# A change to a kernel

A Trainium2 kernel in raw Bass. Each change is traced through the code before it is run; then its result is given, and at the end why.

## The inputs

From the reference program:

~~~python
D_MODEL = 1024
BATCH = 1
SEQ = 256
DEPTH = 2
DEC_BATCH = 8
DEC_SEQ = 8
PAST_LEN = 2048
PAGE_SIZE = 128
N_A_LAYERS = DEPTH // 2
N_B_LAYERS = DEPTH - N_A_LAYERS
FFN_DIM = 2816
GDN_HEADS = 8
GDN_DK = 128
GDN_DV = 128
GDN_QK_DIM = GDN_HEADS * GDN_DK
GDN_V_DIM = GDN_HEADS * GDN_DV
GDN_CONV_DIM = 2 * GDN_QK_DIM + GDN_V_DIM
GDN_IN_DIM = GDN_CONV_DIM + GDN_V_DIM + 2 * GDN_HEADS
CONV_W = 4
GDN_CHUNK = 64
MLA_HEADS = 8
Q_LORA = 512
KV_LORA = 256
NOPE_DIM = 128
ROPE_DIM = 64
V_HEAD_DIM = 128
QK_HEAD_DIM = NOPE_DIM + ROPE_DIM
ROPE_THETA = 10000.0
Q_BLOCK = 128
EPS = 1e-6
kernel_name = "yoco_gdn_mla_macaron_decode_step"
~~~

The reference program's inputs, by name, type and shape:

~~~text
x_prompt: float32 [1, 256, 1024]
x_sample: float32 [8, 8, 1024]
state_gdn: float32 [1, 8, 8, 128, 128]
state_conv: float32 [1, 8, 3, 3072]
cache_ckv: float32 [160, 128, 256]
cache_kpe: float32 [160, 128, 64]
page_table: int32 [8, 16]
norm_pre: float32 [2, 3, 1024]
norm_post: float32 [2, 3, 1024]
ffn_in: float32 [2, 2, 1024, 5632]
ffn_out: float32 [2, 2, 2816, 1024]
gdn_w_in: float32 [1, 1024, 4112]
gdn_conv_w: float32 [1, 4, 3072]
gdn_dt_bias: float32 [1, 8]
gdn_a_log: float32 [1, 8]
gdn_norm: float32 [1, 128]
gdn_w_out: float32 [1, 1024, 1024]
mla_kvin_norm: float32 [1024]
mla_w_dkv: float32 [1024, 320]
mla_kv_norm: float32 [256]
mla_w_uk: float32 [256, 1024]
mla_w_uv: float32 [256, 1024]
mla_w_dq: float32 [1, 1024, 512]
mla_q_norm: float32 [1, 512]
mla_w_uq: float32 [1, 512, 1536]
mla_w_o: float32 [1, 1024, 1024]
~~~

## The kernel

This version passes the check below. Parts that the changes do not touch are left out, as marked.

~~~python
from contextlib import ExitStack
import numpy as np
import concourse.bass as bass
from concourse import mybir
from concourse.alu_op_type import AluOpType as ALU
ACT = mybir.ActivationFunctionType
AX = mybir.AxisListType
F32 = mybir.dt.float32
F32R = mybir.dt.float32r
I32 = mybir.dt.int32
P = 128
D_MODEL, SEQ, DEC_B, DEC_S = 1024, 256, 8, 8
FFN_DIM, HEADS, CONV_W = 2816, 8, 4
PAST, PAGE, KV_LORA, ROPE, NOPE, Q_LORA = 2048, 128, 256, 64, 128, 512
NSMP = DEC_B * DEC_S
TOK = SEQ + NSMP
KT = D_MODEL // P
HT = FFN_DIM // P
CHUNK = 16 * P
# ... lines 20 to 24 left out
PADW = SEQ + 3 + DEC_B * (DEC_S + 3)
CONVN = PADW - 3
# ... lines 27 to 36 left out
COFF, CW = {}, 0
# ... lines 38 to 83 left out
def build(nc, io):
    ctx = ExitStack()
    with ctx:
# ... lines 87 to 90 left out
        raw = [sb(f"raw{i}", [P, CHUNK]) for i in range(2)]
        w_hi = [sb(f"w_hi{i}", [P, CHUNK], F32R) for i in range(2)]
        w_lo = [sb(f"w_lo{i}", [P, CHUNK], F32R) for i in range(2)]
# ... lines 94 to 96 left out
        ones = sb("ones", [P, P])
        epsc = sb("epsc", [P, 1])
        onec = sb("onec", [P, 1])
# ... lines 100 to 103 left out
        sq = [sb(f"sq{i}", [P, TOK]) for i in range(2)]
# ... lines 105 to 130 left out
        AW = 27672
        arena = sb("arena", [P, AW], F32, s2)
# ... lines 133 to 140 left out
        psum = ctx.enter_context(nc.psum_tensor("psum", [P, 8, 512], F32))
        bank = [psum[:, i, :] for i in range(8)]
# ... lines 143 to 146 left out
        raw_landed = [sem(f"raw_landed{i}") for i in range(2)]
        hi_ready, lo_ready, chunk_done = sem("hi_ready"), sem("lo_ready"), sem("chunk_done")
# ... lines 149 to 165 left out
        def split_hi(act, c0, pair=0):
            if isinstance(pair, int) and c0 + 2 * pair >= NCHUNK:
                return
            act.wait_ge(raw_landed[c0 % 2], 16 * (c0 // 2 + 1) + 16 * pair)
            if c0 >= 2:
                act.wait_ge(chunk_done, c0 + 2 * pair - 1)
            act.activation(w_hi[c0 % 2][:, :], raw[c0 % 2][:, :], ACT.Copy).then_inc(hi_ready, 1)
        def split_lo(eng, c0, pair=0):
            if isinstance(pair, int) and c0 + 2 * pair >= NCHUNK:
                return
            eng.wait_ge(hi_ready, c0 + 2 * pair + 1)
            eng.wait_ge(lo_ready, c0 + 2 * pair)
            eng.tensor_tensor(w_lo[c0 % 2][:, :], raw[c0 % 2][:, :], w_hi[c0 % 2][:, :].bitcast(F32),
                              ALU.subtract).then_inc(lo_ready, 1)
# ... lines 180 to 275 left out
        def residual_dve(dve, s, pre=None, q=0, c1=None):
            def scale(m):
# ... lines 278 to 338 left out
        def keep_busy(pe, n, b, width=512):
            src = con[:, COFF["level"]:COFF["level"] + width] if width > P else ones[:, 0:width]
# ... lines 341 to 435 left out
        def ffn_dve(dve, f):
            c = BASE[f"ffn{f}"]
            def tile(i, c0, t, pair=0):
# ... lines 439 to 446 left out
                one = lambda a: a[:, bass.ds(t, 1), :].rearrange("p a t -> p (a t)")
# ... lines 448 to 465 left out
        G = 4
        NG = HEADS // G
        GT = G * TOK
        A_Q = H2
        qkvz = arena[:, A_Q:A_Q + 32 * TOK].rearrange("p (t n) -> p t n", t=32)
        A_PRE = A_Q + 32 * TOK
        pre = arena[:, A_PRE:A_PRE + 24 * PADW].rearrange("p (t n) -> p t n", t=24)
        A_HIST = A_PRE + 24 * PADW
        hist = arena[:, A_HIST:A_HIST + 24 * DEC_B * 3].rearrange("p (t b c) -> p t b c", t=24, b=DEC_B)
        A_CB = A_HIST + 24 * DEC_B * 3
        A_PACK = A_CB + 4 * CONVN
        pack = arena[:, A_PACK:A_PACK + 24 * 27].rearrange("p (t b c) -> p t b c", t=24, b=9)
        A_COL = A_PACK + 24 * 27
        cols = arena[:, A_COL:A_COL + 96].rearrange("p (k u h) -> p k u h", k=4, u=3)
        A_X = A_COL + 96
        assert A_X + GT <= AW
        B_OFF = [A_CB + i * CONVN for i in range(4)] + [A_HIST] + [A_X + i * CONVN for i in range(3)]
        assert A_HIST + CONVN <= A_CB and A_X + 3 * CONVN <= AW
        C_OFF, E_OFF = B_OFF[0:4], B_OFF[4:8]
        cb = [arena[:, o:o + CONVN] for o in C_OFF]
        eb = [arena[:, o:o + CONVN] for o in E_OFF]
        g_row, b_row = tmp[0][0:HEADS, :], tmp[1][0:HEADS, :]
        row = lambda n: y[0:HEADS, n, :]
        def at(off, n, parts=P):
            return arena[0:parts, off:off + n]
        gview = lambda off, n, parts=P: at(off, G * n, parts).rearrange("p (h n) -> p h n", h=G)
        HB = 64
        NS, SLOT0 = [G, G, G // 2], [0, G, 2 * G]
        NSLOT = sum(NS)
        A_DT = 0
        A_LTC = A_DT + 2 * G * P + 2 * HB
        A_LTO = A_LTC + NSLOT * HB
        A_LM = A_LTO + 2 * G * HB
        A_PM = A_LM + 2 * NSLOT * HB
        A_VN0 = A_PM + NSLOT * HB
        A_YS = A_VN0 + G * P
# ... lines 502 to 516 stand in the diff
            n = P if u < 2 else HB
            return at(off + u * G * P, NS[u] * n).rearrange("p (h n) -> p h n", h=NS[u])
        DT, QT = [unit(A_DT, u) for u in range(3)], [unit(A_QT, u) for u in range(3)]
        compact = lambda off: at(off, NSLOT * HB).rearrange("p (h n) -> p h n", h=NSLOT)
        of_unit = lambda a, u: a[:, SLOT0[u]:SLOT0[u] + NS[u], :]
        LTc, PM = compact(A_LTC), compact(A_PM)
        LM = [compact(A_LM + n * NSLOT * HB) for n in range(2)]
        LTo = at(A_LTO, 2 * G * HB).rearrange("p (h n) -> p h n", h=2 * G)
        QF = [gview(A_QF + u * G * P, P) for u in range(2)]
        xq_at = lambda u: A_XQ + 2 * SLOT0[u] * HB
# ... lines 527 to 531 left out
        KGX, QGX = [at(o, G * DEC_B * 32).rearrange("p (h b c) -> p h b c", h=G, b=DEC_B) for o in (A_KGX, A_QGX)]
        def diagonal(a):
            return bass.AP(a.tensor, a.offset, [list(a.ap[0]), list(a.ap[1]), [32 + DEC_S, 4], [1, DEC_S]])
        slots2 = lambda off: at(off, 2 * P).rearrange("p (h n) -> p h n", h=2)
        KDs, VN2, Rs, YS = slots2(A_KDS), slots2(A_VN2), slots2(A_RS), slots2(A_YS)
        VX = [at(A_DT + n * 4 * P, 4 * P).rearrange("p (b v) -> p b v", b=4) for n in range(2)]
        EGL = at(A_EGL, NG * G * 9).rearrange("p (g h c) -> p g h c", g=NG, h=G)
        S0 = at(A_S0, G * DEC_B * P).rearrange("p (h b v) -> p h b v", h=G, b=DEC_B)
# ... lines 540 to 547 stand in the diff
        VN0B, NW1B, S1B, Y0B, VN1B, Y1B, S2B = 5, 7, 5, 2, 6, 7, 6
        OSB = [[3, 1, 3, 1], [1, 3, 4, 0]]
        X_ORDER = [(0, 0), (0, 1), (0, 2), (1, 0), (1, 1), (1, 2), (2, 0), (2, 1), (2, 2), (3, 0), (3, 2), (3, 1),
# ... lines 551 to 554 left out
        LTQT = ["LT0a", "LT0b", "LT0o", "LT1a", "LT1b", "LT1o", "LTs", "QTs", "QT0", "QT1"]
        TK = ["KDs", "KD0", "KD1", "KB1"]
        E_PE = ["R", "VN2", "ysum", "yT", "off0", "off1", "VN0", "NW1", "S1", "y0", "VN1", "y1", "S2"]
        E_ACT = ["VB0", "VB1", "Rs", "VN2", "YS", "ys", "QF0b", "QF0a", "QF1b", "QF1a", "off0", "off1", "VN0", "NW1", "S1", "VN1"]
        E_DVE = ["X60", "X61", "y0", "y1"]
        def count(order, g, what):
            return len(order) * g + order.index(what) + 1
# ... lines 562 to 570 left out
        gate_act, gate_dve, cols_t, cols_ready = sem("gate_act"), sem("gate_dve"), sem("cols_t"), sem("cols_ready")
        pre_ready, conv_first, conv_step, conv_exp = sem("pre_ready"), sem("conv_first"), sem("conv_step"), sem("conv_exp")
        silu_step, sig_ready, qkv_ready, pad_ready = sem("silu_step"), sem("sig_ready"), sem("qkv_ready"), sem("pad_ready")
        QK0 = 8
        zr_ready, z_ready = sem("zr_ready"), sem("z_ready")
        packed, pack_out = sem("packed"), sem("pack_out")
        qk_sq, qk_summed, qk_r, factor_wide, qk_normed = sem("qk_sq"), sem("qk_summed"), sem("qk_r"), sem("factor_wide"), sem("qk_normed")
        gr_done, eg_ready, dt_diff, dt_exp, dt_ready = sem("gr_done"), sem("eg_ready"), sem("dt_diff"), sem("dt_exp"), sem("dt_ready")
        lkqk_done, ltqt_ready = sem("lkqk_done"), sem("ltqt_ready")
# ... lines 580 to 582 left out
        e_pe, e_act, e_dve = sem("e_pe"), sem("e_act"), sem("e_dve")
# ... lines 584 to 587 left out
        NIN = 16
        CI = BASE["qkvz"]
        NQK = 2 * HEADS
        conv_of = lambda i: 3 * (i // 4) + min(i % 4, 3)
        qk_of = lambda i: 2 * (i // 4) + min(i % 4, 2)
        is_conv, is_qk = (lambda i: 0 <= i < NIN and i % 4 < 3), (lambda i: 0 <= i < NIN and i % 4 < 2)
        in_tile = lambda i, n: 8 * (i % 4) + 2 * (i // 4) + n
        q_rsq = [ssum[:, :], r_post[:, :]]
        qsq = [sq[0][:, :], sq[1][:, :], r_post[:, :], ssum[:, :]]
        def wait_multiplied(eng, i):
            if i >= 0:
                if is_conv(i):
                    eng.wait_ge(qkv_ready, QK0 + 4 * (conv_of(i) + 1))
                else:
                    eng.wait_ge(z_ready, 2 * (i // 4 + 1))
        def gdn_in_pe(pe):
            src_hi, src_lo = (lambda k: h_hi[:, k, :]), (lambda k: h_lo[:, k, :])
            dense_pair(pe, BASE["gates"], [bank[5][:, 0:TOK]], [bank[0][:, 0:TOK], bank[1][:, 0:TOK]], KT, 1)
            def proj(i):
                if i >= 2:
                    if is_conv(i - 2):
                        pe.wait_ge(pre_ready, 4 * (conv_of(i - 2) + 1))
                    else:
                        pe.wait_ge(zr_ready, 2 * (i // 4))
# ... lines 612 to 629 stand in the diff
                    pe.wait_ge(con_landed, 32)
                    for k, r in enumerate([b_row, row(5), row(6), g_row]):
                        for p0, n, u in ((0, P, 0), (0, P, 1), (0, HB, 2), (HB, HB, 2)):
# ... lines 633 to 640 stand in the diff
                act.activation(b_row, row(0), ACT.Exp, scale=-1.0).then_inc(gate_act, 1)
                act.activation(row(1), row(1), ACT.Identity, bias=pp("dt", 0, HEADS)).then_inc(gate_act, 1)
                act.activation(lnv[0:HEADS, 0:1], pp("alog", 0, HEADS), ACT.Exp).then_inc(gate_act, 1)
            def gates_1():
                act.wait_ge(gate_dve, 3)
                act.activation(row(2), row(2), ACT.Exp, scale=-1.0).then_inc(gate_act, 1)
                act.wait_ge(gate_act, 4)
                act.activation(row(3), row(2), ACT.Ln, bias=onec[0:HEADS, :]).then_inc(gate_act, 1)
            def gates_2():
                act.wait_ge(gate_dve, 8)
                act.activation(row(5), g_row, ACT.Exp).then_inc(gate_act, 1)
                act.activation(row(7), row(7), ACT.Exp).then_inc(gate_act, 1)
            def first_tap(i):
                prev = [j for j in range(i % 2, i, 2) if is_conv(j)]
                if prev:
                    wait_multiplied(act, prev[-1])
                else:
                    act.wait_ge(qkv_ready, QK0)
                for n in range(2):
                    t = in_tile(i, n)
# ... lines 661 to 719 stand in the diff
                dve.wait_ge(chunk_done, BASE["gates"] + 1)
                dve.tensor_tensor(row(0), bank[5][0:HEADS, 0:TOK], r8, ALU.mult).then_inc(gate_copied, 1)
                dve.tensor_tensor(row(1), bank[5][32:32 + HEADS, 0:TOK], r8, ALU.mult).then_inc(gate_copied, 1)
            def gates_1():
                dve.wait_ge(gate_act, 2)
                dve.tensor_scalar(b_row, b_row, 1.0, None, ALU.add).then_inc(gate_dve, 1)
                dve.wait_ge(gate_dve, 1)
                dve.reciprocal(b_row, b_row).then_inc(gate_dve, 1)
                dve.scalar_tensor_tensor(out=row(2), in0=row(1), scalar=-1.0, in1=row(1), op0=ALU.mult, op1=ALU.max) \
                   .then_inc(gate_dve, 1)
            def to_last(t0, units, n):
                gv = g_row[:, t0:t0 + units * n].rearrange("p (u n) -> p u n", u=units)
                ov = row(7)[:, t0:t0 + units * n].rearrange("p (u n) -> p u n", u=units)
                dve.tensor_tensor(ov, gv[:, :, n - 1:n].to_broadcast([HEADS, units, n]), gv, ALU.subtract) \
                   .then_inc(gate_dve, 1)
# ... lines 735 to 758 left out
            def front(i):
                dve.wait_ge(chunk_done, CI + i + 1)
                for n in range(2):
                    b, t = bank[2 * (i % 2) + n], in_tile(i, n)
                    if is_conv(i):
                        one = pre[:, t, :]
                        dve.tensor_tensor(one[:, 3:3 + SEQ], b[:, 0:SEQ], r_pre[:, 0:SEQ], ALU.mult).then_inc(pre_ready, 1)
                        dve.tensor_tensor(one[:, 3 + SEQ:].rearrange("p (b c) -> p b c", b=DEC_B)[:, :, 3:],
                                          b[:, SEQ:TOK].rearrange("p (b c) -> p b c", b=DEC_B),
                                          r_pre[:, SEQ:TOK].rearrange("p (b c) -> p b c", b=DEC_B), ALU.mult) \
                           .then_inc(pre_ready, 1)
                    else:
                        dve.tensor_tensor(qkvz[:, t, :], b[:, 0:TOK], r_pre[:, :], ALU.mult).then_inc(zr_ready, 1)
            def taps(i):
                c = conv_of(i)
                for w in range(1, CONV_W):
                    for n in range(2):
                        t = in_tile(i, n)
                        if w == 1:
                            dve.wait_ge(conv_first, 2 * c + n + 1)
                        else:
                            dve.wait_ge(conv_step, 6 * c + 2 * (w - 2) + n + 1)
# ... lines 781 to 808 stand in the diff
            dve.tensor_copy(pv[:, :, :, 0:3], hist).then_inc(qkv_ready, QK0 // 2)
# ... lines 810 to 831 stand in the diff
            pv = pre[:, :, 3 + SEQ:PADW].rearrange("p t (b c) -> p t b c", b=DEC_B)
# ... lines 833 to 843 stand in the diff
            return [(n, f) for n in range(NS[u]) for f in range(2)]
        def unit_tok(t, u):
            return qkvz[:, t, UT[u][0]:UT[u][0] + UT[u][1]]
        def level_x(u, n, f):
            return bank[LB[u]][hb(f), n * HB:n * HB + HB]
        def level_e(u, n, f):
            return bank[LB[u]][hb(f), (NS[u] + n) * HB:(NS[u] + n) * HB + HB]
        def core_pe_first(pe, g):
# ... lines 852 to 858 stand in the diff
            for i in range(G):
                pick = ident[0:HEADS, G * g + i:G * g + i + 1].to_broadcast([HEADS, P])
                pe.matmul(bank[GB[i]][:, 0:TOK], pick, g_row, start=True, stop=True).then_inc(gr_done, 1)
# ... lines 862 to 867 stand in the diff
                for i in range(G):
                    h = G * g + i
# ... lines 870 to 872 left out
        def states_pe(pe, g, lv, spot):
            what, s = S0_AT.get((lv, spot), (None, 0))
            if what is None:
# ... lines 876 to 882 stand in the diff
                    pe.wait_ge(s1_landed, 16 * (g + 1))
            else:
                pe.wait_ge(qg_ready, 5 * g + 4)
                pe.wait_ge(ltqt_ready, count(LTQT, g, "QT1"))
            b = bank[KSB if what == "keys" else QSB]
            outs = [b[32 * c:32 * c + 32, s * P:s * P + P] for c in range(4)]
            if what == "keys":
                for c in range(4):
                    t0 = SEQ + 32 * (c % 2)
                    pe.matmul(outs[c], qkvz[:, 2 * HEADS + G * g + 2 * (c // 2) + s, t0:t0 + 32],
                              cc("negid", P), start=(s == 0), stop=False, skip_group_check=True)
            for n in range(4):
                for c in range(4):
                    i, smp = 2 * (c // 2) + s, 4 * (c % 2) + n
# ... lines 897 to 910 left out
        def samples_out_pe(pe, g):
            pe.wait_ge(e_act, count(E_ACT, g, "VN2"))
# ... lines 913 to 917 left out
        def samples_turned_pe(pe, g):
            pe.wait_ge(e_act, count(E_ACT, g, "YS"))
            for s in range(2):
                for f in range(2):
                    last = pe.matmul(bank[YTB[f]][:, s * HB:s * HB + HB], YS[hb(f), s, :], ident[hb(f), hb(f)],
                                     start=True, stop=True)
            last.then_inc(e_pe, 1)
        def updates_pe(pe, g, s):
# ... lines 926 to 933 stand in the diff
                last = pe.matmul(bank[SUB[r]][:, :], KDs[32 * r:32 * r + 32, s, :], VX[s][32 * r:32 * r + 32, :, :],
                                 start=True, stop=True)
            last.then_inc(su_done, 1)
        def norm_sum_pe(pe, g, i):
            n = G * g + i
            pe.wait_ge(o_sq, n + 1)
            if g + 1 < NG:
                if i >= 2:
                    pe.wait_ge(qk_r, NQK + n - 1)
                else:
                    pe.wait_ge(e_act, count(E_ACT, g + 1, "VB1"))
            else:
                pe.wait_ge(s0_ready, NSU * NG)
            pe.matmul(bank[OSB[g][i]][:, 0:TOK], ones[:, :], qsq[i], start=True, stop=True).then_inc(qk_summed, 1)
        def core_pe(pe, g):
            if g > 0:
                core_pe_first(pe, g)
                pe.wait_ge(st_out, G * g)
# ... lines 952 to 958 stand in the diff
                pe.wait_ge(eg_ready, G * g + 1)
                pe.wait_ge(dt_diff, 12 * g + 9)
                for i in range(G):
                    h, s, f = G * g + i, i % 2, i // 2
                    k = unit_tok(HEADS + h, 2)
                    pe.matmul(bank[SSB][hb(f), s * HB:s * HB + HB], k, k, start=True, stop=True)
                    pe.matmul(bank[SSB][hb(f), (2 + s) * HB:(3 + s) * HB], k, unit_tok(h, 2), start=True, stop=True)
                    last = pe.matmul(bank[SSB][hb(f), (2 + s) * P:(3 + s) * P], k, ident, start=True, stop=True)
# ... lines 967 to 1013 left out
            for lv in range(1, NLEV):
# ... lines 1015 to 1027 left out
                    sample_values_pe(pe, g)
                if lv == 4:
                    updates_pe(pe, g, 0)
# ... lines 1031 to 1036 stand in the diff
            pe.wait_ge(e_act, count(E_ACT, g, "ys"))
            for u in range(2):
                pe.wait_ge(pq_ready, pq_at(g, NLEV - 1, u))
                for i in range(G):
                    pe.matmul(bank[X6B[u]][hb(1), i * HB:i * HB + HB], LTo[hb(0), G * u + i, :],
                              of_unit(PM, u)[hb(0), i, :], start=True, stop=True)
                e_of(u).then_inc(x_done, 1)
            updates_pe(pe, g, 1)
            for u in range(2):
                pe.wait_ge(e_dve, count(E_DVE, g, f"X6{u}"))
                pe.wait_ge(e_act, count(E_ACT, g, f"QF{u}a"))
# ... lines 1048 to 1094 left out
        def norm_root_act(act, g, i):
            n = G * g + i
            act.wait_ge(qk_summed, NQK + n + 1)
            act.activation(qsq[i], bank[OSB[g][i]][:, 0:TOK], ACT.Ln, scale=1 / P, bias=epsc[:, :]).then_inc(qk_r, 1)
            act.wait_ge(qk_r, NQK + n + 1)
            act.activation(qsq[i], qsq[i], ACT.Exp, scale=-0.5).then_inc(factor_wide, 1)
        def core_act_first(act, g):
            if g > 0:
                act.wait_ge(pad_ready, g)
                act.wait_ge(qg_ready, 5 * g)
            for i in range(G):
                act.wait_ge(gr_done, G * g + i + 1)
                act.activation(EG[:, i, :], bank[GB[i]][:, 0:TOK], ACT.Exp).then_inc(eg_ready, 1)
        def core_act(act, g):
            if g > 0:
                core_act_first(act, g)
# ... lines 1111 to 1116 stand in the diff
                   .then_inc(e_act, 1)
            def take(lv, u):
                act.wait_ge(x_done, x_at(g, lv, u))
                n = NS[u] * HB
                if lv == 1:
                    act.activation(XQ[u][:, 0:n], bank[LB[u]][:, 0:n], ACT.Copy).then_inc(x_taken, 1)
                elif (lv, u) == (3, 2):
                    act.activation(XQ[u][:, n:2 * n], bank[LB[u]][:, n:2 * n], ACT.Copy).then_inc(x_taken, 1)
                else:
                    act.activation(XQ[u], bank[LB[u]][:, 0:2 * n], ACT.Copy).then_inc(x_taken, 1)
            def squares(lo, hi):
                for i in range(lo, hi):
                    act.activation(qsq[i], y[:, G * (g - 1) + i, :], ACT.Square).then_inc(o_sq, 1)
            two = lambda b: bank[b][:, 0:2 * P].rearrange("p (h n) -> p h n", h=2)
            values(0)
            take(1, 0)
# ... lines 1133 to 1138 stand in the diff
            take(2, 0)
            take(2, 1)
            take(2, 2)
            act.wait_ge(e_pe, count(E_PE, g, "R"))
# ... lines 1143 to 1151 stand in the diff
            act.wait_ge(e_pe, count(E_PE, g, "VN2"))
# ... lines 1153 to 1170 stand in the diff
                    act.activation(QF[u][hb(f), :, hb(f)], heads(LB[u], HB, hb(f), G * HB), ACT.Copy).then_inc(e_act, 1)
            for u in range(2):
                act.wait_ge(e_pe, count(E_PE, g, f"off{u}"))
                act.activation(QF[u][hb(0), :, hb(1)], heads(LB[u], HB, hb(0)), ACT.Copy, scale=-1.0).then_inc(e_act, 1)
            act.wait_ge(e_pe, count(E_PE, g, "VN0"))
            act.activation(VN0, heads(VN0B), ACT.Copy).then_inc(e_act, 1)
            act.wait_ge(e_pe, count(E_PE, g, "NW1"))
            act.activation(NW1, heads(NW1B), ACT.Copy, scale=-1.0).then_inc(e_act, 1)
            act.wait_ge(e_pe, count(E_PE, g, "S1"))
            if g > 0:
                act.wait_ge(sp_out, 16 * g)
            act.activation(S1, heads(S1B), ACT.Copy).then_inc(e_act, 1)
            act.wait_ge(e_pe, count(E_PE, g, "VN1"))
            act.activation(VN1, heads(VN1B), ACT.Copy).then_inc(e_act, 1)
# ... lines 1185 to 1189 left out
        def core_dve_first(dve, g, units):
            if g == 0:
                dve.wait_ge(cols_ready, 3)
            for u in units:
                t0, n = UT[u]
                for i in range(G):
                    h = G * g + i
                    dve.wait_ge(eg_ready, h + 1)
                    if u < 2:
                        dve.scalar_tensor_tensor(out=DT[u][:, i, :], in0=bank[GB[i]][:, t0:t0 + n],
                                                 scalar=cols[:, 3, u, h:h + 1], in1=cc("mask_p", P),
                                                 op0=ALU.subtract, op1=ALU.min).then_inc(dt_diff, 1)
                    else:
                        p, s = hb(i // 2), i % 2
                        dve.scalar_tensor_tensor(out=DT[2][p, s, :], in0=bank[GB[i]][p, t0:t0 + n],
                                                 scalar=cols[p, 3, 2, 2 * g + s:2 * g + s + 1],
                                                 in1=con[p, COFF["mask_s"]:COFF["mask_s"] + HB],
                                                 op0=ALU.subtract, op1=ALU.min).then_inc(dt_diff, 1)
        def core_dve(dve, g):
            h0 = G * g
            qt, kt = qkvz[:, h0:h0 + G, :], qkvz[:, HEADS + h0:HEADS + h0 + G, :]
            def col(kind, u):
# ... lines 1212 to 1222 stand in the diff
                dve.tensor_tensor(DT[u], DT[u], col(0, u), ALU.mult).then_inc(dt_ready, 1)
                dve.wait_ge(dt_ready, 3 * g + u + 1)
            def keys(u):
                decays(u)
                dve.wait_ge(lkqk_done, 5 * g + 2 * u + 1)
                kk = heads(KKB[u])
                for f in range(2):
                    dve.tensor_tensor(of_unit(LTc, u)[hb(f), :, :], kk[hb(f), :, hb(f)], DT[u][hb(f), :, hb(f)],
                                      ALU.mult).then_inc(ltqt_ready, 1)
                dve.tensor_tensor(LTo[hb(0), G * u:G * u + G, :], kk[hb(0), :, hb(1)], DT[u][hb(0), :, hb(1)],
                                  ALU.mult).then_inc(ltqt_ready, 1)
            def queries(u):
                dve.wait_ge(lkqk_done, 5 * g + 2 * u + 2)
                dve.tensor_tensor(QT[u], heads(QKB[u]), DT[u], ALU.mult).then_inc(ltqt_ready, 1)
# ... lines 1237 to 1248 left out
            def gated(a, dst):
                for q in range(2):
                    t0 = SEQ + 32 * q
                    one = lambda v: v[:, :, t0:t0 + 32].rearrange("p h (b t) -> p h b t", b=4)
# ... lines 1253 to 1276 left out
            def states(s, rows):
                dve.wait_ge(su_done, 2 * g + s + 1)
                for r in rows:
                    i = 2 * (r // 2) + s
                    for n in range(4):
                        b = 4 * (r % 2) + n
                        one = S0[:, s0_of(i), b, :]
# ... lines 1284 to 1286 left out
            def gates_out(gn):
                for i in range(G):
                    h = G * gn + i
                    dve.scalar_tensor_tensor(out=qkvz[:, 24 + h, :], in0=y[:, h, :], scalar=pp("onorm", 0),
                                             in1=qkvz[:, 24 + h, :], op0=ALU.mult, op1=ALU.mult).then_inc(o_step, 1)
            def normed(gn, lo, hi):
                for i in range(lo, hi):
                    h = G * gn + i
                    dve.wait_ge(factor_wide, NQK + h + 1)
                    dve.wait_ge(o_step, 2 * G * gn + i + 1)
                    dve.tensor_tensor(y[:, h, :], qkvz[:, 24 + h, :], qsq[i], ALU.mult).then_inc(o_step, 1)
            def out_copy(b, t0, name):
                dve.wait_ge(e_pe, count(E_PE, g, name))
                dve.tensor_copy(y[:, h0:h0 + G, t0:t0 + P], heads(b)).then_inc(e_dve, 1)
# ... lines 1301 to 1306 stand in the diff
            level(0, 1)
            queries(0)
# ... lines 1309 to 1314 stand in the diff
            level(1, 1)
            keys_decayed(1)
            level(1, 2)
            keys_gated()
            level(2, 0)
            gated_queries()
            level(2, 1)
            dve.tensor_copy(EGL[:, g, :, :], EG[:, :, SEQ - 1:TOK:DEC_S]).then_inc(pad_ready, 1)
# ... lines 1323 to 1331 stand in the diff
            spread(1)
            if g > 0:
                normed(g - 1, 0, 2)
            states(0, (0, 1))
# ... lines 1336 to 1346 stand in the diff
            if g + 1 == NG:
                dve.wait_ge(e_dve, len(E_DVE) * NG)
                for i in range(G):
                    dve.tensor_tensor(qsq[i], y[:, h0 + i, :], y[:, h0 + i, :], ALU.mult).then_inc(o_sq, 1)
            dve.wait_ge(e_pe, count(E_PE, g, "S2"))
# ... lines 1352 to 1663 left out
        S_BANK, PS_BANK, PP_BANK, PO_BANK, T_BANK, V_BANK, C_BANK = 0, 2, 3, 3, 4, 5, (6, 7)
# ... lines 1665 to 1690 left out
        def p_exp_act(act, n):
            nk = (PU[n][1] + 1) * P
            act.wait_ge(ps_max, 2 * n + 2)
            act.activation(ps_[n % 4][:, 0:nk], ps_[n % 4][:, 0:nk], ACT.Exp, scale=SCALE,
                           bias=pst[:, 4 * n + 1:4 * n + 2], accum_out=pst[:, 4 * n + 2:4 * n + 3]).then_inc(ps_exp, 1)
# ... lines 1696 to 1708 left out
        def p_mask_dve(dve, n):
# ... lines 1710 to 1714 left out
            dst, src = ps_[n % 4], bank[PS_BANK]
# ... lines 1716 to 1751 left out
        def new_exp_act(act, p):
            act.wait_ge(n_stat, 3 * p + 3)
            act.activation(sn[:, p * NSMP:(p + 1) * NSMP], sn[:, p * NSMP:(p + 1) * NSMP], ACT.Exp, scale=SCALE,
                           bias=nst(1, p), accum_out=nst(2, p)).then_inc(n_exp, 1)
# ... lines 1756 to 1872 left out
        def attention_act(act):
            def numerators(i):
# ... lines 1875 to 1877 left out
                act.activation(pbuf[i % 2].rearrange("p (g f n) -> p f g n", g=QP, f=2), s_banks(), ACT.Exp, scale=SCALE,
                               bias=ust(i, 2), accum_out=ust(i, 3)) \
# ... lines 1880 to 2359 left out
~~~

## The check

Each version is built for the chip and then run in the instruction-level simulator with its race detector on. The run must end, and the outputs must be finite and agree with the reference within bounds. A version can fail by a data race, a semaphore race, a deadlock, NaN or inf, wrong values, a read of memory that it has not written, or a refusal by the build. The simulator fills memory that was never written with NaN and refuses most reads of bytes that still belong to an earlier tile.

## Change 1, to the kernel above

~~~diff
--- before.py
+++ after.py
@@ -502,15 +502,15 @@
         assert A_YS + 2 * P <= H2
         A_S0 = A_PRE
         A_QT = A_S0 + G * DEC_B * P
-        A_QF = A_QT + 2 * G * P + 2 * HB
-        A_XQ = A_QF + 2 * G * P
-        A_KDS = A_XQ + 2 * NSLOT * HB
+        A_KGX = A_QT + 2 * G * P + 2 * HB
+        A_QGX = A_KGX + G * DEC_B * 32
+        A_XQ = A_QGX + G * DEC_B * 32
+        A_QF = A_XQ + 2 * NSLOT * HB
+        A_KDS = A_QF + 2 * G * P
         A_VN2 = A_KDS + 2 * P
         A_VN1 = A_VN2 + 2 * P
         A_RS = A_VN1 + G * P
-        A_KGX = A_RS + 2 * P
-        A_QGX = A_KGX + G * DEC_B * 32
-        assert A_QGX + G * DEC_B * 32 <= A_COL and A_KGX >= B_OFF[4] + CONVN
+        assert A_XQ <= A_HIST and A_RS + 2 * P <= A_COL
         A_S1, A_NW1, A_EGL = A_X, A_X + G * P, A_X + 2 * G * P
         assert A_EGL + NG * G * 9 <= AW
         def unit(off, u):
@@ -540,8 +540,8 @@
         s0_of = lambda i: 2 * (i % 2) + i // 2
         S0_HALF = G * DEC_B * P // 2
         UT = [(0, P), (P, P), (SEQ, NSMP)]
-        GB = [4, 1, 3, 0]
-        KKB, QKB, KTB, VTB, SSB = [2, 6], [5, 7], [1, 0], [3, 1], 4
+        GB = [4, 1, 5, 0]
+        KKB, QKB, KTB, VTB, SSB = [2, 6], [3, 7], [1, 0], [5, 1], 4
         LB = [2, 6, 4]
         KSB, QSB, YTB, SUB, RB = 5, 7, [5, 7], [1, 3, 4, 0], 0
         X6B = [5, 7]
@@ -612,18 +612,10 @@
                 b = 2 * (i % 2)
                 dense_in(pe, CI + i, 0, 2, KT, [bank[b][:, 0:TOK], bank[b + 1][:, 0:TOK]], src_hi, src_lo) \
                     .then_inc(chunk_done, 1)
-            def square_sums(i):
-                for n in range(2):
-                    t = 2 * qk_of(i) + n
-                    pe.wait_ge(qk_sq, t + 1)
-                    if t >= 2:
-                        pe.wait_ge(qk_r, t - 1)
-                    pe.matmul(bank[6 + n][:, 0:TOK], ones[:, :], sq[n][:, :], start=True, stop=True).then_inc(qk_summed, 1)
-            for i in range(1, NIN + 2):
-                if i < NIN:
-                    proj(i)
+            for i in range(1, NIN):
+                proj(i)
                 if is_qk(i - 4):
-                    square_sums(i - 4)
+                    square_sums_pe(pe, i - 4, (6, 7))
                 if i == 6:
                     pe.wait_ge(gate_dve, 9)
                     pe.wait_ge(gate_act, 7)
@@ -633,8 +625,90 @@
                             last = pe.matmul(bank[5][p0:p0 + n, (k * 3 + u) * 8:(k * 3 + u) * 8 + 8],
                                              r[:, UT[u][0]:UT[u][0] + n], ident[0:HEADS, 0:HEADS], start=True, stop=True)
                     last.then_inc(cols_t, 1)
-                if i == NIN:
-                    core_pe_first(pe, 0)
+            core_pe_first(pe, 0)
+        def square_sums_pe(pe, i, banks):
+            for n in range(2):
+                t = 2 * qk_of(i) + n
+                pe.wait_ge(qk_sq, t + 1)
+                if t >= 2:
+                    pe.wait_ge(qk_r, t - 1)
+                pe.matmul(bank[banks[n]][:, 0:TOK], ones[:, :], sq[n][:, :], start=True, stop=True).then_inc(qk_summed, 1)
+        def sigmoid_act(act, i):
+            wait_multiplied(act, i - 2)
+            e = eb[2 * (i % 2):2 * (i % 2) + 2]
+            if not is_conv(i):
+                e = [a[:, 0:TOK] for a in e]
+            for n in range(2):
+                if is_conv(i):
+                    act.wait_ge(conv_step, 6 * conv_of(i) + 5 + n)
+                    src = cb[2 * (i % 2) + n]
+                else:
+                    act.wait_ge(zr_ready, 2 * (i // 4) + n + 1)
+                    src = qkvz[:, in_tile(i, n), :]
+                act.activation(e[n], src, ACT.Exp, scale=-1.0).then_inc(conv_exp, 1)
+            for n in range(2):
+                act.wait_ge(conv_exp, 2 * i + n + 1)
+                act.activation(e[n], e[n], ACT.Ln, bias=onec[:, :]).then_inc(silu_step, 1)
+            for n in range(2):
+                act.wait_ge(silu_step, 2 * i + n + 1)
+                act.activation(e[n], e[n], ACT.Exp, scale=-1.0).then_inc(sig_ready, 1)
+        def square_act(act, i):
+            for n in range(2):
+                t = 2 * qk_of(i) + n
+                act.wait_ge(qkv_ready, QK0 + 4 * conv_of(i) + 2 * (n + 1))
+                if t >= 2:
+                    act.wait_ge(qk_summed, t - 1)
+                act.activation(sq[n][:, :], qkvz[:, in_tile(i, n), :], ACT.Square).then_inc(qk_sq, 1)
+        def inverse_root_act(act, i, banks):
+            for n in range(2):
+                t = 2 * qk_of(i) + n
+                act.wait_ge(qk_summed, t + 1)
+                if t >= 2:
+                    act.wait_ge(qk_normed, t - 1)
+                act.activation(q_rsq[n], bank[banks[n]][:, 0:TOK], ACT.Ln, bias=epsc[:, :]).then_inc(qk_r, 1)
+            for n in range(2):
+                t = 2 * qk_of(i) + n
+                act.wait_ge(qk_r, t + 1)
+                act.activation(q_rsq[n], q_rsq[n], ACT.Exp, scale=-0.5).then_inc(factor_wide, 1)
+        def multiply_dve(dve, i):
+            for n in range(2):
+                dve.wait_ge(sig_ready, 2 * i + n + 1)
+                one = qkvz[:, in_tile(i, n), :]
+                if is_conv(i):
+                    c, e = C_OFF[2 * (i % 2) + n], E_OFF[2 * (i % 2) + n]
+                    dve.tensor_tensor(one[:, 0:SEQ], arena[:, c:c + SEQ], arena[:, e:e + SEQ], ALU.mult) \
+                       .then_inc(qkv_ready, 1)
+                    smp = lambda o: arena[:, o + SEQ + 3:o + SEQ + 3 + DEC_B * (DEC_S + 3)] \
+                        .rearrange("p (b c) -> p b c", b=DEC_B)[:, :, 0:DEC_S]
+                    dve.tensor_tensor(one[:, SEQ:TOK].rearrange("p (b c) -> p b c", b=DEC_B), smp(c), smp(e), ALU.mult) \
+                       .then_inc(qkv_ready, 1)
+                else:
+                    dve.wait_ge(zr_ready, 2 * (i // 4) + n + 1)
+                    dve.tensor_tensor(one, one, eb[2 * (i % 2) + n][:, 0:TOK], ALU.mult).then_inc(z_ready, 1)
+        def normalise_dve(dve, i):
+            for n in range(2):
+                one = qkvz[:, in_tile(i, n), :]
+                dve.wait_ge(factor_wide, 2 * qk_of(i) + n + 1)
+                dve.wait_ge(qkv_ready, QK0 + 4 * (conv_of(i) + 1))
+                dve.scalar_tensor_tensor(out=one, in0=one, scalar=P ** -0.5 if i % 4 == 0 else 1.0, in1=q_rsq[n],
+                                         op0=ALU.mult, op1=ALU.mult).then_inc(qk_normed, 1)
+        QUARTER = CHUNK // 4
+        def split_hi_part(act, c, q):
+            if q == 0:
+                act.wait_ge(raw_landed[c % 2], 16 * (c // 2 + 1))
+                act.wait_ge(chunk_done, c - 1)
+            n = slice(q * QUARTER, (q + 1) * QUARTER)
+            last = act.activation(w_hi[c % 2][:, n], raw[c % 2][:, n], ACT.Copy)
+            if q == 3:
+                last.then_inc(hi_ready, 1)
+        def split_lo_part(dve, c, q):
+            if q == 0:
+                dve.wait_ge(hi_ready, c + 1)
+                dve.wait_ge(lo_ready, c)
+            n = slice(q * QUARTER, (q + 1) * QUARTER)
+            last = dve.tensor_tensor(w_lo[c % 2][:, n], raw[c % 2][:, n], w_hi[c % 2][:, n].bitcast(F32), ALU.subtract)
+            if q == 3:
+                last.then_inc(lo_ready, 1)
         def gdn_in_act(act):
             def gates_0():
                 act.wait_ge(gate_copied, 2)
@@ -661,59 +735,20 @@
                     act.wait_ge(pre_ready, 4 * conv_of(i) + 2 * (n + 1))
                     act.activation(cb[2 * (i % 2) + n], pre[:, t, 0:CONVN], ACT.Identity,
                                    scale=pp("conv", CONV_W * t)).then_inc(conv_first, 1)
-            def sigmoid(i):
-                wait_multiplied(act, i - 2)
-                e = eb[2 * (i % 2):2 * (i % 2) + 2]
-                if not is_conv(i):
-                    e = [a[:, 0:TOK] for a in e]
-                for n in range(2):
-                    if is_conv(i):
-                        act.wait_ge(conv_step, 6 * conv_of(i) + 5 + n)
-                        src = cb[2 * (i % 2) + n]
-                    else:
-                        act.wait_ge(zr_ready, 2 * (i // 4) + n + 1)
-                        src = qkvz[:, in_tile(i, n), :]
-                    act.activation(e[n], src, ACT.Exp, scale=-1.0).then_inc(conv_exp, 1)
-                for n in range(2):
-                    act.wait_ge(conv_exp, 2 * i + n + 1)
-                    act.activation(e[n], e[n], ACT.Ln, bias=onec[:, :]).then_inc(silu_step, 1)
-                for n in range(2):
-                    act.wait_ge(silu_step, 2 * i + n + 1)
-                    act.activation(e[n], e[n], ACT.Exp, scale=-1.0).then_inc(sig_ready, 1)
-            def square(i):
-                for n in range(2):
-                    t = 2 * qk_of(i) + n
-                    act.wait_ge(qkv_ready, QK0 + 4 * conv_of(i) + 2 * (n + 1))
-                    if t >= 2:
-                        act.wait_ge(qk_summed, t - 1)
-                    act.activation(sq[n][:, :], qkvz[:, in_tile(i, n), :], ACT.Square).then_inc(qk_sq, 1)
-            def inverse_root(i):
-                for n in range(2):
-                    t = 2 * qk_of(i) + n
-                    act.wait_ge(qk_summed, t + 1)
-                    if t >= 2:
-                        act.wait_ge(qk_normed, t - 1)
-                    act.activation(q_rsq[n], bank[6 + n][:, 0:TOK], ACT.Ln, bias=epsc[:, :]).then_inc(qk_r, 1)
-                for n in range(2):
-                    t = 2 * qk_of(i) + n
-                    act.wait_ge(qk_r, t + 1)
-                    act.activation(q_rsq[n], q_rsq[n], ACT.Exp, scale=-0.5).then_inc(factor_wide, 1)
             split_hi(act, CI + 1)
-            for i in range(NIN + 3):
-                if i < NIN:
-                    split_hi(act, CI + i + 2)
-                    if is_conv(i):
-                        first_tap(i)
-                if 0 <= i - 1 < NIN:
-                    sigmoid(i - 1)
+            for i in range(NIN - 1):
+                split_hi(act, CI + i + 2)
+                if is_conv(i):
+                    first_tap(i)
+                if i >= 1:
+                    sigmoid_act(act, i - 1)
                 if is_qk(i - 2):
-                    square(i - 2)
+                    square_act(act, i - 2)
                 if is_qk(i - 4):
-                    inverse_root(i - 4)
+                    inverse_root_act(act, i - 4, (6, 7))
                 if i < 3:
                     (gates_0, gates_1, gates_2)[i]()
-                if i == NIN:
-                    core_act_first(act, 0)
+            core_act_first(act, 0)
         def gdn_in_dve(dve):
             r8 = r_pre[0:HEADS, :]
             def gates_0():
@@ -781,28 +816,6 @@
                         a = cb[2 * (i % 2) + n]
                         dve.scalar_tensor_tensor(out=a, in0=pre[:, t, w:w + CONVN], scalar=pp("conv", CONV_W * t + w),
                                                  in1=a, op0=ALU.mult, op1=ALU.add).then_inc(conv_step, 1)
-            def multiply(i):
-                for n in range(2):
-                    dve.wait_ge(sig_ready, 2 * i + n + 1)
-                    one = qkvz[:, in_tile(i, n), :]
-                    if is_conv(i):
-                        c, e = C_OFF[2 * (i % 2) + n], E_OFF[2 * (i % 2) + n]
-                        dve.tensor_tensor(one[:, 0:SEQ], arena[:, c:c + SEQ], arena[:, e:e + SEQ], ALU.mult) \
-                           .then_inc(qkv_ready, 1)
-                        smp = lambda o: arena[:, o + SEQ + 3:o + SEQ + 3 + DEC_B * (DEC_S + 3)] \
-                            .rearrange("p (b c) -> p b c", b=DEC_B)[:, :, 0:DEC_S]
-                        dve.tensor_tensor(one[:, SEQ:TOK].rearrange("p (b c) -> p b c", b=DEC_B), smp(c), smp(e), ALU.mult) \
-                           .then_inc(qkv_ready, 1)
-                    else:
-                        dve.wait_ge(zr_ready, 2 * (i // 4) + n + 1)
-                        dve.tensor_tensor(one, one, eb[2 * (i % 2) + n][:, 0:TOK], ALU.mult).then_inc(z_ready, 1)
-            def normalise(i):
-                for n in range(2):
-                    one = qkvz[:, in_tile(i, n), :]
-                    dve.wait_ge(factor_wide, 2 * qk_of(i) + n + 1)
-                    dve.wait_ge(qkv_ready, QK0 + 4 * (conv_of(i) + 1))
-                    dve.scalar_tensor_tensor(out=one, in0=one, scalar=P ** -0.5 if i % 4 == 0 else 1.0, in1=q_rsq[n],
-                                             op0=ALU.mult, op1=ALU.mult).then_inc(qk_normed, 1)
             dve.wait_ge(s0_landed, 16)
             dve.memset(pre[:, :, 0:3], 0.0).then_inc(qkv_ready, QK0 // 2)
             pv = pre[:, :, 3 + SEQ:PADW].rearrange("p t (b c) -> p t b c", b=DEC_B)
@@ -810,22 +823,21 @@
             dve.wait_ge(rpre_ready, 2)
             gates_0()
             split_lo(dve, CI + 1)
-            for i in range(NIN + 3):
-                if i < NIN:
-                    front(i)
-                    split_lo(dve, CI + i + 2)
-                if i == NIN + 1:
-                    core_dve_first(dve, 0, (0, 1))
+            for i in range(NIN - 1):
+                front(i)
+                split_lo(dve, CI + i + 2)
                 if is_qk(i - 5):
-                    normalise(i - 5)
+                    normalise_dve(dve, i - 5)
                 if is_conv(i):
                     taps(i)
-                if 0 <= i - 1 < NIN:
-                    multiply(i - 1)
+                if 1 <= i < NIN - 2:
+                    multiply_dve(dve, i - 1)
                 if i < 3:
                     (gates_1, gates_2, gates_3)[i]()
                 if i == 8:
                     gate_columns()
+            front(NIN - 1)
+            core_dve_first(dve, 0, (0, 1))
         def gdn_in_pool(pool):
             pool.wait_ge(pre_ready, 48)
             pool.tensor_copy(pack[:, :, 0, :], pre[:, :, SEQ:SEQ + 3]).then_inc(packed, 1)
@@ -833,11 +845,11 @@
             pool.tensor_copy(pack[:, :, 1:9, :], pv[:, :, :, DEC_S:DEC_S + 3]).then_inc(packed, 1)
             pool.wait_ge(packed, 2)
             pool.dma_start(io["conv_t"], arena[:, A_PACK:A_PACK + 24 * 27]).then_inc(pack_out, 16)
-            pool.wait_ge(qkv_ready, QK0 + 48)
+            pool.wait_ge(conv_step, 6 * 3 * HEADS // 2)
             pool.dma_start(at(A_S0, S0_HALF), io["s0"][0][:, 0:S0_HALF]).then_inc(s0_landed, 16)
             pool.dma_start(at(A_S0 + S0_HALF, S0_HALF), io["s0"][0][:, S0_HALF:]).then_inc(s1_landed, 16)
+            pool.memset(at(A_KGX, 2 * G * DEC_B * 32), 0.0).then_inc(packed, 1)
             pool.wait_ge(pack_out, 16)
-            pool.memset(at(A_KGX, 2 * G * DEC_B * 32), 0.0).then_inc(packed, 1)
         def hb(f):
             return slice(f * HB, f * HB + HB)
         def tiles_of(u):
@@ -852,7 +864,6 @@
             if g == 0:
                 pe.wait_ge(cols_ready, 3)
                 pe.wait_ge(pre_ready, 48)
-                pe.wait_ge(zr_ready, 8)
             else:
                 pe.wait_ge(s0_ready, NSU * g)
                 pe.wait_ge(e_act, count(E_ACT, g - 1, "S1"))
@@ -862,6 +873,8 @@
             pe.wait_ge(qk_normed, 2 * HEADS if g else HEADS)
             if g > 0:
                 pe.wait_ge(e_dve, count(E_DVE, g - 1, "y0"))
+            else:
+                pe.wait_ge(zr_ready, 8)
             products(pe, g, 0)
         def products(pe, g, u):
             for b, t in ((KKB[u], HEADS), (QKB[u], 0)):
@@ -876,7 +889,7 @@
                 return
             if what == "keys":
                 pe.wait_ge(qg_ready, 5 * g + 2)
-                pe.wait_ge(ltqt_ready, count(LTQT, g, "QT0"))
+                pe.wait_ge(e_act, count(E_ACT, g, "VB0"))
                 if s == 0:
                     pe.wait_ge(s0_landed, 16 * (g + 2))
                 else:
@@ -926,8 +939,7 @@
             pe.wait_ge(vx_ready, 2 * g + s + 1)
             if s == 0:
                 pe.wait_ge(e_act, count(E_ACT, g, "VB1"))
-                if g > 0:
-                    pe.wait_ge(qk_r, NQK + G * g)
+                pe.wait_ge(qk_r, NQK + G * g)
             else:
                 pe.wait_ge(s0_ready, NSU * g + NSU // 2)
             for r in range(4):
@@ -952,7 +964,7 @@
                 pe.wait_ge(e_dve, count(E_DVE, g - 1, "y1"))
                 pe.wait_ge(qkv_ready, QK0 + 48)
             else:
-                pe.wait_ge(qk_r, NQK)
+                pe.wait_ge(qk_r, NQK - 4)
                 pe.wait_ge(qkv_ready, QK0 + 24)
             products(pe, g, 1)
             def sample_products():
@@ -1031,6 +1043,11 @@
                 d_of(lv, 1)
                 if lv < 3:
                     d_of(lv, 2)
+                if g == 0 and lv in (2, 3):
+                    if lv == 2:
+                        pe.wait_ge(ltqt_ready, count(LTQT, g, "QT0"))
+                        pe.wait_ge(e_act, count(E_ACT, g, "VB1"))
+                    square_sums_pe(pe, NIN - 4 + lv - 2, (3, 1))
                 if g > 0 and lv in (2, 3):
                     for i in range(2):
                         norm_sum_pe(pe, g - 1, 2 * (lv - 2) + i)
@@ -1111,6 +1128,8 @@
             for u in range(3):
                 act.wait_ge(dt_diff, 12 * g + 4 * (u + 1))
                 act.activation(DT[u], DT[u], ACT.Exp).then_inc(dt_exp, 1)
+                if g == 0 and u == 0:
+                    sigmoid_act(act, NIN - 2)
             def values(u):
                 act.wait_ge(tk_done, 4 * g + 2 * u + 2)
                 act.activation(qkvz[:, 2 * HEADS + G * g:2 * HEADS + G * g + G, u * P:u * P + P], heads(VTB[u]), ACT.Copy) \
@@ -1133,6 +1152,8 @@
             take(1, 1)
             take(1, 2)
             values(1)
+            if g == 0:
+                sigmoid_act(act, NIN - 1)
             if g > 0:
                 act.wait_ge(e_dve, len(E_DVE) * g)
                 squares(0, 2)
@@ -1143,9 +1164,13 @@
             act.activation(Rs, two(KSB), ACT.Copy, scale=-1.0).then_inc(e_act, 1)
             if g > 0:
                 squares(2, 4)
+            else:
+                square_act(act, NIN - 3)
             take(3, 0)
             take(3, 2)
             take(3, 1)
+            if g == 0:
+                inverse_root_act(act, NIN - 4, (3, 1))
             if g > 0:
                 norm_root_act(act, g - 1, 0)
                 norm_root_act(act, g - 1, 1)
@@ -1153,18 +1178,27 @@
             act.activation(VN2, two(RB), ACT.Copy).then_inc(e_act, 1)
             take(4, 0)
             take(4, 1)
+            if g == 0:
+                split_hi_part(act, CI + NIN + 1, 0)
+                split_hi_part(act, CI + NIN + 1, 1)
             act.wait_ge(e_pe, count(E_PE, g, "ysum"))
             act.activation(YS, two(QSB), ACT.Copy).then_inc(e_act, 1)
+            if g == 0:
+                inverse_root_act(act, NIN - 3, (3, 1))
             if g > 0:
                 norm_root_act(act, g - 1, 2)
                 norm_root_act(act, g - 1, 3)
             take(5, 0)
+            if g == 0:
+                split_hi_part(act, CI + NIN + 1, 2)
             act.wait_ge(e_pe, count(E_PE, g, "yT"))
             for f in range(2):
                 last = act.activation(y[:, G * g + 2 * f:G * g + 2 * f + 2, SEQ:TOK],
                                       bank[YTB[f]][:, 0:2 * HB].rearrange("p (h n) -> p h n", h=2), ACT.Copy)
             last.then_inc(e_act, 1)
             take(5, 1)
+            if g == 0:
+                split_hi_part(act, CI + NIN + 1, 3)
             for u in range(2):
                 act.wait_ge(x_done, x_at(g, 6, u))
                 for f in (1, 0):
@@ -1212,11 +1246,7 @@
                 c = cols[:, kind, u, h0:h0 + G] if u < 2 else cols[:, kind, 2, 2 * g:2 * g + 2]
                 n = P if u < 2 or kind else HB
                 return c.unsqueeze(2).to_broadcast([P, NS[u], n])
-            if g == 0:
-                dve.wait_ge(packed, 3)
-                for u in range(2):
-                    dve.memset(QF[u][hb(1), :, hb(0)], 0.0).then_inc(gate_dve, 1)
-            else:
+            if g > 0:
                 core_dve_first(dve, g, (0, 1))
             def decays(u):
                 dve.wait_ge(dt_exp, 3 * g + u + 1)
@@ -1301,6 +1331,13 @@
             keys(0)
             core_dve_first(dve, g, (2,))
             keys(1)
+            if g == 0:
+                multiply_dve(dve, NIN - 3)
+                multiply_dve(dve, NIN - 2)
+                dve.wait_ge(packed, 2)
+                dve.wait_ge(qkv_ready, QK0 + 48)
+                for u in range(2):
+                    dve.memset(QF[u][hb(1), :, hb(0)], 0.0).then_inc(gate_dve, 1)
             level(0, 0)
             decays(2)
             samples()
@@ -1309,6 +1346,8 @@
             keys_decayed(0)
             level(0, 2)
             queries(1)
+            if g == 0:
+                dve.wait_ge(packed, 3)
             gated(kt, KGX)
             level(1, 0)
             gated(qt, QGX)
@@ -1323,9 +1362,13 @@
             level(2, 2)
             if g > 0:
                 gates_out(g - 1)
+            else:
+                multiply_dve(dve, NIN - 1)
             level(3, 0)
             level(3, 1)
             dve.wait_ge(pad_ready, g + 1)
+            if g == 0:
+                normalise_dve(dve, NIN - 4)
             level(4, 0)
             spread(0)
             level(4, 1)
@@ -1336,11 +1379,16 @@
             level(5, 0)
             states(0, (2, 3))
             level(5, 1)
+            if g == 0:
+                normalise_dve(dve, NIN - 3)
             for u in range(2):
                 dve.wait_ge(x_done, x_at(g, 6, u))
                 dve.tensor_copy(LTo[hb(1), G * u:G * u + G, :], heads(X6B[u], HB, hb(1))).then_inc(e_dve, 1)
             states(1, range(4))
             out_copy(Y0B, 0, "y0")
+            if g == 0:
+                for q in range(4):
+                    split_lo_part(dve, CI + NIN + 1, q)
             if g > 0:
                 normed(g - 1, 2, 4)
             out_copy(Y1B, P, "y1")
~~~

### Trace

1. Hunks in order.
   - Layout: KGX/QGX move below XQ; QF, KDS, VN2, VN1 and RS move up; new assert.
   - Banks: GB[2] 3→5, QKB[0] 5→3, VTB[0] 3→5.
   - PE input loop: stops at 15; `square_sums_pe` gets a bank argument.
   - Helpers are hoisted; `split_hi_part`/`split_lo_part` are new.
   - ACT and DVE input loops stop at i=14, with the tail moved into core g=0.
   - Pool: S0 loads wait on `conv_step`; the memset moves ahead of `wait_ge(pack_out, 16)`.
   - PE: `zr_ready` moves later; "keys" waits on VB0; `qk_r` limits change; square sums at lv 2 and 3.
   - ACT core: sigmoids 14 and 15, square 13, roots 12 and 13, quarter splits.
   - DVE core: multiplies 13 to 15, QF memset, normalises 12 and 13, quarter splits.

2. Layout in words relative to A_PRE. S0 0–4096, QT 4096–5248, KGX 5248–6272, QGX 6272–7296, XQ 7296–8576, QF 8576–9600, KDS 9600–9856, VN2 9856–10112, VN1 10112–10624, RS 10624–10880. HIST is 8328, CB 8904–10280, PACK 10280–10928, COL 10928, X 11024. Both assert terms hold (7296 ≤ 8328, 10880 ≤ 10928).

3. Does QF's memset hit live conv buffers? cb0/cb1 are 8904–9592 and eb0 is 8328–8672. `multiply_dve(dve, NIN - 2)` reads them, and `dve.wait_ge(qkv_ready, QK0 + 48)` = 56 is reached only when all 12 conv chunks have added 4. Closed there. XQ[2] (8320–8576) also meets eb0. `take(1, 2)` needs unit 2's keys, which `samples()` makes after this point on DVE.

4. KDS and VN2 lie over cb2/cb3, last read by multiply 13, which comes before level(0,0). S1 and NW1 over eb1–eb3: multiply 15 precedes level(3,0), and ACT writes S1 far later. EGL starts at A_X+1024; sigmoid 15 writes eb3 at A_X+688 to 1008. No contact.

5. Do the S0 loads start too early? Each conv chunk adds 6 to `conv_step`; 12 chunks give 72 = `6 * 3 * HEADS // 2`. All taps of `pre` are finished, and the pool's own copies are covered by `packed` 2. DVE writes QT after `dve.wait_ge(packed, 2)`. KGX waits on `packed` 3.

6. Bank swap. At g=0 proj(15) fills banks 2 and 3. The GB set 4,1,5,0 avoids both, bank 1 is covered by `pre_ready` 48, and bank 5 by `cols_ready` 3. `products(pe, g, 0)` writes 2 and 3 after `zr_ready` 8. At g=1 bank 5's last read is S1, and `count(E_ACT, g - 1, "S1")` is waited on before GB. KSB=5 follows VTB[0]=5, hence the VB0 wait.

7. Is bank 3 free for square sums and norm sums at lv 2? At g=0 the QT0 and VB1 waits cover banks 3 and 1. At g=1, lv 2, `norm_sum_pe` waits on `o_sq` and VB1, while DVE reads bank 3 in `queries(0)`. DVE runs `queries(0)` before level(1,1). The lines of `x_of` that wait on `pq_ready` are left out; the printed level-6 form waits on `pq_at`. No failure can be rested on this place.

8. Counts. Loop multiplies cover 0–12, squares up to 12, roots and normalises up to 9. So `qk_r` is 12 = NQK−4 when banks 6 and 7 are free, and `qk_normed` is 12. Root 12 needs `qk_normed` 11 and 12, which are met. Square 13 needs `qk_summed` 13 and 14 from the lv 2 sums, which need VB1, QT0, `qk_sq` 14 and `qk_r` 12, already waited for. The lv 3 sums need `qk_r` 13 and 14 from root 12, queued after take(3,1). Root 13 needs `qk_normed` 13 and 14 from normalise 12, before level(4,0).

9. Could `updates_pe(0)` deadlock on `qk_r` 16? Root 13 follows YS on ACT. At g=1 the same wait asks for 20, and `norm_root_act(…, 3)` also follows YS, so the PE order already supports that shape. Sigmoid 14 needs multiply 12; sigmoid 15 needs `qkv_ready` 52 from multiply 13. No cycle.

10. Quarter splits for c=CI+17: `chunk_done` c−1 frees the buffer of chunk c−2, and `hi_ready` c+1 follows quarter 3. ACT and DVE queues are strict FIFO, and the quarters touch disjoint columns. `lo_ready` c is already reached by CI+16. Counts agree with the removed full splits.

11. Now the pack store: `pool.dma_start(io["conv_t"], arena[:, A_PACK:A_PACK + 24 * 27])` reads 10280–10928. Who overwrites it? Before the change QGX stood at 9856–10880, and its memset came after `pool.wait_ge(pack_out, 16)`, so `packed` 3 also meant the store had finished. Now the memset raises `packed` to 3 before that wait. KGX/QGX no longer touch the pack, but RS (10624–10880) lies wholly inside it and VN1 (10112–10624) partly.

12. Is the Rs write ordered behind the store? ACT runs `act.wait_ge(e_pe, count(E_PE, g, "R"))` and then `act.activation(Rs, two(KSB), ...)`. R rests on PE "keys": `qg_ready`, VB0, and `s0_landed` 32. DVE's contribution holds `packed` 3, which no longer includes `pack_out`. `s0_landed` comes from a later pool DMA issued without a wait on the first. The only `pack_out` wait shown follows the memset, and nothing printed of this g=0 chain uses a pool event after it.

13. Could queue order close it? The Trainium skill's DMA page says that within one queue of one DMA engine a completed later descriptor implies an earlier one has finished reading. It also says nothing orders DMAs across the 16 engines, and gives the completion semaphore as the author's ordering. Both DMAs are issued from the pool, so real bytes are probably safe, but no semaphore edge is shown. How the race detector treats queue order is not shown. Part of the R chain is left out, though no consumer of `pack_out` other than the pool's own wait appears in the changed hunks.

14. Weighing. Counts, banks and deferred work are consistent. The one unclosed item is the ACT write of Rs (later VN1) against the `conv_t` store's read of the pack, opened by moving the memset ahead of the wait. It depends on no particular schedule for a happens-before detector. The forecast is a data race there; the main route to a pass is a detector that credits DMA queue order.

Verdict before the run: it fails with a data race (chance of passing: 40 in 100).

### Result

The version passed the check.

## Why change 1 passed

A near version failed with a data race:

~~~text
PsumBankConflict: PSUM bank conflict (core 0): PE WRITE(psum) and the earlier Activation READ(psum) both use PSUM bank 1, partitions 0-31, and nothing orders them: the earlier instruction is Activation instruction #387 and engine PE is only synchronized with Activation instructions through #381.
Prior Instruction I-3730 : ACT Activation wait:S[qk_normed]>=14 out=[dt.float32@r_post_set:[[320, 128], [1, 320]]] in=[dt.float32@psum_set+512:[[4096, 128], [1, 320]], dt.float32@epsc_set:[[1, 128], [1, 1]], 1, 0] func=ActivationFunctionType.Ln  update:S[qk_r]++1
[cut]
~~~

From that version to this one:

~~~diff
--- before.py
+++ after.py
@@ -940,6 +940,5 @@
             if s == 0:
                 pe.wait_ge(e_act, count(E_ACT, g, "VB1"))
-                if g > 0:
-                    pe.wait_ge(qk_r, NQK + G * g)
+                pe.wait_ge(qk_r, NQK + G * g)
             else:
                 pe.wait_ge(s0_ready, NSU * g + NSU // 2)
~~~

At g=0 the deferred square sums use banks (3, 1). `inverse_root_act(act, NIN - 3, (3, 1))` reads them with its `Ln` activations. For chunk 13, `qk_of` gives 7, so t is 14 and 15. The n=1 activation waits for `qk_normed` 14, reads bank 1, writes `r_post` and raises `qk_r` to 16.

At lv 4, `updates_pe(pe, g, 0)` overwrites bank 1 first, since `SUB[0]` is 1. The line that orders this is `pe.wait_ge(qk_r, NQK + G * g)`, which is 16 at g=0.

The near version kept `if g > 0:` in front of that wait. The message prints this very activation (`wait:S[qk_normed]>=14`, bank 1 input, `r_post` output) against a PE write, with PE synchronized only through Activation #381 of #387. That `updates_pe` is the writer is likely: the PE instruction is cut, but only this wait differs. The VB1 wait cannot help, because VB1 is signalled before chunk 13's roots.

The decisive rule comes from the message: two engines may not use one bank on the same partitions unordered. The PSUM page says the same of the chip, per bank and 32-partition quadrant, with a collision error and wrong or dropped data. The near version on a chip: not run.

The trace in hindsight. Step 13 went wrong. It quoted the rule that a later completed descriptor means an earlier one has finished reading, then set against it that "nothing orders DMAs across the 16 engines" and that no semaphore edge is shown. Overwriting the pack needs only the store's reads to be over. Both DMAs are issued by the pool, and the DMA page gives SWDGE one queue with all 16 engines posting. PE "keys" at g=0 waits for `s0_landed` 32, the full count of the S0 load issued after the `conv_t` store. Each engine's post then follows that engine's share of the store's reads, so by the page's rule the Rs write is ordered. That the race detector credits this same edge is likely; the pass does not show which edge it used.

Step 9 met `qk_r` 16 and asked only about deadlock. It never asked what the wait protects. `SUB = [1,3,4,0]` beside root 13 on `(3, 1)` showed the bank 1 and bank 3 reuse before any run. Step 7 left the g=1 bank 3 reuse open; the run reported nothing there.

To carry over. When work is deferred onto PSUM banks that a later phase reuses, find the last reader's semaphore value and check that the next writer waits for it in the first group too. Before calling a Pool-issued DMA's source unprotected, check whether the full count of a later DMA on the same queue and the same 16 engines already implies that its reads are over.
